# A change to a kernel

A Trainium2 kernel in Tile for eight cores. Each change is traced through the code before it is run; then its result is given, and at the end why.

## The inputs

From the reference program:

~~~python
D_MODEL = 1024
BATCH = 1
SEQ = 512
DEPTH = 1
HEAD_DIM = 64
BLK = 128
RMS_EPS = 1e-6
NSA_HEADS = 8
NSA_KV_GROUPS = 2
NSA_CMP_LEN = 32
NSA_CMP_STRIDE = 16
NSA_CMP_HIDDEN = 256
NSA_SLC_LEN = 64
NSA_N_SEL = 16
NSA_WINDOW = 512
DIL_CONFIGS = ((128, 1), (512, 4), (2048, 16))
DIL_HEADS_PER_GROUP = 4
DIL_HEADS = DIL_HEADS_PER_GROUP * len(DIL_CONFIGS)
D_FF = ((8 * D_MODEL // 3 + 127) // 128) * 128
Q_NSA = NSA_HEADS * HEAD_DIM
KV_NSA = NSA_KV_GROUPS * HEAD_DIM
GATE_NSA = NSA_HEADS * 3
QKV_DIL = DIL_HEADS * HEAD_DIM
IN_DIM = Q_NSA + 6 * KV_NSA + GATE_NSA + 3 * QKV_DIL + 2 * D_MODEL
DIL_OUT = DIL_HEADS_PER_GROUP * HEAD_DIM
kernel_name = "hybrid_nsa_dilated_macaron_block"
_drawn_inputs = setup_float32
def setup_float32(seed: int = 0) -> dict:
    key = jax.random.key(0)
    ks = iter(jax.random.split(key, 32))
    def w(shape, fan_in):
        return jax.random.normal(next(ks), (DEPTH,) + shape, jnp.float32) * fan_in ** -0.5
    def gain():
        return 1.0 + 0.01 * jax.random.normal(next(ks), (DEPTH, D_MODEL), jnp.float32)
    inp = {}
    inp["x"] = jax.random.normal(next(ks), (BATCH, SEQ, D_MODEL), jnp.float32)
    inp["ffn1_pre"] = gain()
    inp["ffn1_post"] = gain()
    inp["ffn1_w_gate"] = w((D_MODEL, D_FF), D_MODEL)
    inp["ffn1_w_up"] = w((D_MODEL, D_FF), D_MODEL)
    inp["ffn1_w_down"] = w((D_FF, D_MODEL), D_FF)
    inp["mix_pre"] = gain()
    inp["mix_post"] = gain()
    inp["w_in"] = w((D_MODEL, IN_DIM), D_MODEL)
    inp["nsa_pe_k"] = 0.1 * jax.random.normal(next(ks), (DEPTH, NSA_CMP_LEN, HEAD_DIM), jnp.float32)
    inp["nsa_w_ck1"] = w((NSA_CMP_LEN * HEAD_DIM, NSA_CMP_HIDDEN), NSA_CMP_LEN * HEAD_DIM)
    inp["nsa_w_ck2"] = w((NSA_CMP_HIDDEN, HEAD_DIM), NSA_CMP_HIDDEN)
    inp["nsa_pe_v"] = 0.1 * jax.random.normal(next(ks), (DEPTH, NSA_CMP_LEN, HEAD_DIM), jnp.float32)
    inp["nsa_w_cv1"] = w((NSA_CMP_LEN * HEAD_DIM, NSA_CMP_HIDDEN), NSA_CMP_LEN * HEAD_DIM)
    inp["nsa_w_cv2"] = w((NSA_CMP_HIDDEN, HEAD_DIM), NSA_CMP_HIDDEN)
    inp["w_nsa_o"] = w((Q_NSA, D_MODEL), Q_NSA)
    inp["w_dil_o"] = w((DIL_OUT, D_MODEL), DIL_OUT)
    inp["w_mix_out"] = w((D_MODEL, D_MODEL), D_MODEL)
    inp["ffn2_pre"] = gain()
    inp["ffn2_post"] = gain()
    inp["ffn2_w_gate"] = w((D_MODEL, D_FF), D_MODEL)
    inp["ffn2_w_up"] = w((D_MODEL, D_FF), D_MODEL)
    inp["ffn2_w_down"] = w((D_FF, D_MODEL), D_FF)
    return inp
def setup_float32(seed=0):
    import zlib
    import numpy as np
    out = dict(_drawn_inputs(seed))
    spreads = {}
    factors = {'ffn1_pre': 6.258,
     'ffn1_post': 8.0,
     'mix_pre': 5.249,
     'mix_post': 47.695,
     'nsa_pe_k': 8.0,
     'ffn2_pre': 64.0,
     'ffn2_post': 64.0,
     'nsa_pe_v': 8.0}
    for name, (base, spread) in spreads.items():
        noise = np.random.default_rng([zlib.crc32(name.encode()), seed]).standard_normal(out[name].shape)
        drawn = base * np.exp(spread * noise) if base else spread * noise
        out[name] = __import__('jax').numpy.asarray(drawn.astype(out[name].dtype))
    for name, factor in factors.items():
        out[name] = (out[name] * factor).astype(out[name].dtype)
    return out
def setup_inputs():
    return {k: jnp.asarray(v).astype(jnp.bfloat16) for k, v in setup_float32(0).items()}
~~~

## The kernel

This version passes the check below. Parts that the changes do not touch are left out, as marked.

~~~python
import numpy as np
import ml_dtypes
import concourse.bass as bass
from concourse import mybir
AF = mybir.ActivationFunctionType
ALU = mybir.AluOpType
AX = mybir.AxisListType
BF = mybir.dt.bfloat16
F32 = mybir.dt.float32
F16 = mybir.dt.float16
I32 = mybir.dt.int32
HS = 2.0 ** -6
G8 = [list(range(8))]
NEG = -1.0e30
# ... lines 15 to 17 left out
QN, KS, KW, KD0, QD, KD1, KD2, QKW = 0, 256, 512, 768, 1024, 1408, 1536, 1664
# ... lines 19 to 33 left out
def _consts():
    bf = ml_dtypes.bfloat16
    t = _tok()
    c0 = np.zeros((128, 128 + 1024 + 128), np.float32)
    c0[:, :128] = np.eye(128)
    for qb in range(2):
        tq = t[qb * 128:(qb + 1) * 128]
        m = np.where(t[None, :] <= tq[:, None], 0.0, NEG)
        for br in range(2):
# ... lines 43 to 48 left out
    c1 = np.zeros((2, 128, 1536), np.float32)
    for b in range(2):
# ... lines 51 to 54 left out
        g1 = np.where((do >= 0) & (do % 4 == 0), 0.0, NEG)
        g2 = np.where((do >= 0) & (do % 16 == 0), 0.0, NEG)
        c1[b, :, 256:384] = g1
        c1[b, :, 384:512] = g2
        dA = d + 256
# ... lines 60 to 96 left out
def kernel(tc, ins, outs):
    nc = tc.nc
    PE, DVE, ACT, POOL, SP = nc.tensor, nc.vector, nc.scalar, nc.gpsimd, nc.sync
    out = outs[0]
    pid = nc.partition_id()
    c0, c1, c2, c3 = _consts()
# ... lines 103 to 107 left out
    with ExitStack() as es:
        wp = es.enter_context(tc.sbuf_pool(name="w", bufs=1))
        sp = es.enter_context(tc.sbuf_pool(name="s", bufs=1))
        rp = es.enter_context(tc.sbuf_pool(name="r", bufs=2))
        pp = es.enter_context(tc.psum_pool(name="ps", bufs=1))
        def ps(tag, shape, dt=F32, bufs=2):
            return pp.tile(shape, dt, name="p_" + tag, tag=tag, bufs=bufs)
# ... lines 115 to 119 left out
        ident = wp.tile([128, 128], BF, name="ident")
        ACT.dma_start(out=ident[:], in_=dc0[:, 0:128])
        ident = ident[:]
# ... lines 123 to 134 left out
        def load(out, in_, ev=None):
# ... lines 136 to 139 left out
        def ffn_tiles(pre):
            return (wp.tile([128, 8, 352], BF, name=pre + "g", tag="fwg"), wp.tile([128, 8, 352], BF, name=pre + "u", tag="fwu"),
                    wp.tile([128, 3, 1024], BF, name=pre + "d", tag="fwd"))
        def load_gu(pre, W, ev=None):
            load(W[0][:], ins[pre + "_w_gate"][0].rearrange("(k p) c -> p k c", p=128), ev)
            load(W[1][:], ins[pre + "_w_up"][0].rearrange("(k p) c -> p k c", p=128), ev)
        def load_d(pre, W, ev=None):
            load(W[2][:, 0:2, :], ins[pre + "_w_down"][0, 0:256].rearrange("(k p) c -> p k c", p=128), ev)
            load(W[2][0:96, 2, :], ins[pre + "_w_down"][0, 256:352], ev)
        w1 = ffn_tiles("ffn1")
# ... lines 150 to 157 left out
        WT = [wp.tile([128, 8, 64 * len(c)], BF, name=f"wt{i}") for i, c in enumerate(WTc)]
        def load_wt(i, ev):
            for u, o in enumerate(WTc[i]):
                load(WT[i][:, :, 64 * u:64 * u + 64], win[:, :, bass.ds(o, 64)], ev)
        WV = wp.tile([128, 8, 323], BF, name="wv")
        def load_wv(ev):
            for d, o, n in ((0, kvo(3), 64), (64, kvo(5), 64), (128, dlo(2, 0), 64), (192, 1280 + 3 * pid, 3),
                            (195, dlo(2, 1), 64), (259, dlo(2, 2), 64)):
                load(WV[:, :, d:d + n], win[:, :, bass.ds(o, n)], ev)
# ... lines 167 to 171 left out
        QK = [sp.tile([68, QKW], F16, name=f"qk{h}") for h in range(2)]
        kc = sp.tile([65, 32], F16, name="kc")
        DVE.memset(kc[0:64, :], 0.0)
        cst = wp.tile([128, 1280], BF, name="cst")
        dm = wp.tile([128, 1536], BF, name="dm")
        def load_masks(ev):
            for h in range(2):
                load(QK[h][64:68, :], dc2[bass.ds(pid, 1), h].rearrange("a r c -> (a r) c"), ev)
            load(kc[64:65, :], dc3[:, :], ev)
            load(cst[:, 128:1280], dc0[:, 128:1280], ev)
            load(dm[:], dc1[bass.ds(pid % 2, 1)].rearrange("a p c -> (a p) c"), ev)
        WM = wp.tile([128, 8, 2, 128], BF, name="wm")
        wno = wp.tile([128, 8, 128], BF, name="wno")
        wmx = wp.tile([128, 8, 1024], BF, name="wmx")
# ... lines 186 to 191 stand in the diff
            for u in range(4):
                load(wmx[:, 2 * u:2 * u + 2], ins["w_mix_out"][0, 256 * u:256 * u + 256].rearrange("(k p) c -> p k c", p=128), ev)
        ones = wp.tile([128, 128], BF, name="ones")
        DVE.memset(ones[:], 1.0)
        epsr = wp.tile([1, 2, 2, 32], BF, name="epsr")
        for i, sc in enumerate((1.0, HS * HS)):
            v = 1024 * EPS * sc
# ... lines 199 to 204 left out
        for i in range(2):
            t = sp.tile([128, 32 + 512 + 4], F16, name=f"t2{i}")
            POOL.memset(t[:, 0:32], 0.0)
            POOL.memset(t[64:128, 540:548], 0.0)
            T2.append(t)
        def gains0():
            p = ps("t", [128, 8], BF)
            PE.transpose(p[:], gl0[:], ident[0:8, 0:8])
            DVE.tensor_copy(g0T[:], p[:])
        def gains():
            glt = ps("t", [128, 128], BF)
            PE.transpose(glt[:], gl[:], ident)
            DVE.tensor_scalar(out=gT[:], in0=glt[:, 0:48], scalar1=32.0 * RC[2], scalar2=None, op0=ALU.mult)
            for i in (1, 5):
                DVE.tensor_scalar(out=gT[:, 8 * i:8 * i + 8], in0=gT[:, 8 * i:8 * i + 8], scalar1=0.5, scalar2=None, op0=ALU.mult)
            for i in range(2):
                DVE.tensor_copy(T2[i][:, 0:32:2], glt[:, 48 + 16 * i:64 + 16 * i])
        gk = sp.tile([128, 2, 2, 32], BF, name="gk")
        POOL.memset(gk[:], 0.0)
        xT = [sp.tile([128, 8, 32], F32, name=f"xT{h}") for h in range(2)]
        def first_norm():
            sq = rp.tile([64, 1024], BF, name="xsq", tag="xsq", bufs=1)
            ss = rp.tile([64, 1], F32, name="xss")
            ACT.activation(sq[:], xs[:], AF.Square, accum_out=ss[:])
            DVE.tensor_scalar(out=ss[:], in0=ss[:], scalar1=1.0 / 1024, scalar2=EPS, op0=ALU.mult, op1=ALU.add)
            r = rsq(ss[:], 1, "x")
            xn = sp.tile([64, 1024], F16, name="xn")
            DVE.tensor_scalar(out=xn[:], in0=xs[:], scalar1=r[:], scalar2=RC[2], op0=ALU.mult, op1=ALU.mult)
            tp = ps("t", [128, 8, 64], F16)
            for d in range(8):
                PE.transpose(tp[:, d, :], xn[:, 128 * d:128 * d + 128], id16[0:64, 0:64])
            hs = []
            for h in range(2):
                hh = sp.tile([128, 8, 32], F16, name=f"ha{h}")
                DVE.tensor_tensor(out=hh[:], in0=tp[:, :, 32 * h:32 * h + 32], in1=bc_t(g0T[:]), op=ALU.mult)
                hs.append(hh)
            return hs
        def load_state():
            xp = ps("t", [128, 8, 64], BF)
            for d in range(8):
                PE.transpose(xp[:, d, :], xs[:, 128 * d:128 * d + 128], ident[0:64, 0:64])
            for h in range(2):
                DVE.tensor_copy(xT[h][:], xp[:, :, 32 * h:32 * h + 32])
        def bc_t(ap):
            return ap.unsqueeze(2).to_broadcast([128, 8, 32])
        def rsq(ss, n, nm):
            p = ss.shape[0]
            y, a, b = (rp.tile([p, n], F32, name=k + nm, tag=k) for k in ("ny", "na", "nb"))
            DVE.tensor_scalar(out=y[:].bitcast(I32), in0=ss.bitcast(I32), scalar1=-0.5, scalar2=float(0x5f3759df), op0=ALU.mult, op1=ALU.add)
            DVE.tensor_tensor(out=a[:], in0=y[:], in1=y[:], op=ALU.mult)
            DVE.tensor_tensor(out=b[:], in0=a[:], in1=ss, op=ALU.mult)
# ... lines 256 to 289 stand in the diff
            p = ps("mm", [128, 512])
            for _ in range(n):
                PE.matmul(p[:, 0:cols], ones[:], junk[:, 0:cols], start=True, stop=True)
        class Co:
            def __init__(self, g):
# ... lines 295 to 305 stand in the diff
                    self.step()
                return self.v
        def coll(out_ap, in_ap, stream, **kw):
# ... lines 309 to 312 left out
        def gather_h(hh, h, nm, dt):
            if nm[0] == "b":
                o = sp.tile([128, 8, 256], dt, name="hg" + nm)
                coll(o[:].rearrange("p k (r t) -> p k r t", t=32), hh[:], f"s{h}", repeat="R p k t -> S p k R t")
                return o
            o = sp.tile([128, 8, 8, 32], dt, name="hg" + nm, tag=f"hga{h}")
            coll(o[:].rearrange("p r k t -> p r (k t)"), hh[:].rearrange("p k t -> p (k t)"), f"s{h}", repeat="R p f -> S p R f")
            return o
        def ffn(hg, W, h, nm, dt, hook=None):
            wg, wu, wd = W
            hid = sp.tile([128, 3, 256], dt, name="hid" + nm, tag=f"hid{h}")
            for ct in range(3):
                m = 128 if ct < 2 else 96
                gu = ps("mm" if ct < 2 else "s", [128, 2, 256])
                for k in range(8):
                    mm = PE.matmul(gu[0:m, 0, :], wg[:, k, 128 * ct:128 * ct + m], hg[:, :, k, :], start=(k == 0), stop=(k == 7))
                    if hook and ct == 0 and k == 0:
                        hook(mm)
# ... lines 331 to 336 stand in the diff
                yield
            snd = sp.tile([128, 8, 8, 32], dt, name="sd" + nm, tag=f"sd{h}")
            def down(o, dp, cts):
                for e in range(2):
                    d = 2 * dp + e
# ... lines 342 to 344 left out
            def send(o, dp):
                ov = snd[:, :, 2 * dp:2 * dp + 2, :].rearrange("p s d t -> p d s t")
                iv = o[:].rearrange("p d (s t) -> p d s t", t=32)
                ACT.activation(ov, iv, AF.Copy)
            oo = [ps("mm", [128, 2, 256]) for _ in range(2)]
            for ct in range(2):
                for dp in range(2):
                    for e in range(2):
                        d = 2 * dp + e
                        PE.matmul(oo[dp][:, e, :], wd[:, ct, 128 * d:128 * d + 128], hid[:, ct, :], start=(ct == 0 and e == 0), stop=False)
            yield
            for dp in range(2):
# ... lines 357 to 369 stand in the diff
        def reduce(rcv, which, hook=None):
            f = ps("r", [128, 8, 32])
            for r in range(8):
                mm = PE.matmul(f[:].rearrange("p d t -> p (d t)"), id16[:] if which < 2 else ident, rcv[:, r, :], start=(r == 0), stop=(r == 7))
                if hook and r == 0:
# ... lines 375 to 391 stand in the diff
                    mm = PE.matmul(p[:], WT[i][:, k, :], hg[:, k, :], start=(k == 0), stop=(k == 7))
                    if hook and i == 2 and k == 0:
                        hook(mm)
                yield
                if i == 0:
                    evac(0, q[0:64, QN:QN + 256], p[0:64], 0.125)
                    evac(1, q[0:64, KS:KS + 256], p[64:128])
                elif i == 1:
                    evac(0, q[0:64, KW:KW + 256], p[0:64])
                    evac(1, q[0:64, KD0:KD0 + 256], p[64:128])
                else:
                    for kv in range(2):
                        src = p[64 * kv:64 * kv + 64].rearrange("p (c i) -> p c i", c=4)
                        b0 = 32 + 256 * h
                        d0 = T2[kv][0:64, b0:b0 + 256].rearrange("p (i c) -> p c i", c=4)
# ... lines 407 to 422 stand in the diff
                m = 128 if i < 2 else 64
                for k in range(8):
                    PE.matmul(p[0:m, i, :], WT[3 + i][:, k, :], ho[:, k, :], start=(k == 0), stop=(k == 7))
            yield
            evac(0, q[0:64, QD:QD + 128], p[0:64, 0], 0.125)
            evac(1, q[0:64, QD + 128:QD + 256], p[64:128, 0], 0.125)
# ... lines 429 to 439 stand in the diff
            for u in range(2):
                for k in range(8):
                    PE.matmul(p[:, u, :], WM[:, k, u, :], hg[:, k, :], start=(k == 0), stop=(k == 7))
                yield
            ACT.activation(MG[h][:], p[:], AF.Tanh, scale=0.5)
        vc = [None] * 2
        pe_sb = sp.tile([128, 2, 2], F32, name="pe_sb")
        def compress(h):
            n = 17 if h == 0 else 16
            st = 0 if h == 0 else 17 * 16
            hp = ps("mm", [128, 2, 2, n])
            for kv, w in enumerate((wck, wcv)):
                for hh in range(2):
# ... lines 453 to 458 stand in the diff
            else:
                src, nb, c_0 = hp[:], 16, 15
            u = rp.tile([128, 2, 2, nb], F32, name="cu", tag=f"cu{h}")
            DVE.tensor_tensor(out=u[:], in0=src, in1=pe_sb[:].unsqueeze(3).to_broadcast([128, 2, 2, nb]), op=ALU.add)
            a = rp.tile([128, 2, 2, nb], F32, name="ca", tag=f"ca{h}")
            DVE.scalar_tensor_tensor(out=a[:], in0=u[:], scalar=0.044715, in1=u[:], op0=ALU.mult, op1=ALU.mult)
            DVE.scalar_tensor_tensor(out=a[:], in0=a[:], scalar=1.0, in1=u[:], op0=ALU.add, op1=ALU.mult)
            th = rp.tile([128, 2, 2, nb], F32, name="cth", tag=f"cth{h}")
            ACT.activation(th[:], a[:], AF.Tanh, scale=0.7978845608028654)
            DVE.scalar_tensor_tensor(out=gk[:, :, :, c_0:c_0 + nb], in0=th[:], scalar=1.0, in1=u[:], op0=ALU.add, op1=ALU.mult)
            yield
            kp = ps("mm", [64, 64 + 64])
            nv = 16 if h == 0 else 32
            for hh in range(2):
# ... lines 473 to 508 stand in the diff
                    S = ps("s", [128, 2, 256])
# ... lines 510 to 614 stand in the diff
                vs = [Vt[0][:, 0, 128:192], Vt[0][:, 1, 128:192], Vo[0][:, 0:64], Vo[0][:, 64:128]]
            else:
                vs = [Vt[0][:, 0, 128:192], Vt[0][:, 1, 128:192], Vt[1][:, 0, 128:192], Vt[1][:, 1, 128:192],
                      Vo[0][:, 0:64], Vo[1][:, 0:64], Vo[0][:, 64:128], Vo[1][:, 64:128]]
# ... lines 619 to 645 stand in the diff
            f = ps("r", [128, 8, 32])
            for d in range(8):
                for r in range(8):
                    mm = PE.matmul(f[:, d, :], wmx[:, r, 128 * d:128 * d + 128], yr[:, r, :], start=(r == 0), stop=(r == 7))
                    if hook and d + r == 0:
                        hook(mm)
            return f
        def final(h):
            xb = sp.tile([128, 8, 32], BF, name=f"xb{h}")
            DVE.tensor_copy(xb[:], xT[h][:])
            tp = ps("t", [32, 1024], BF)
            for d in range(8):
                PE.transpose(tp[:, 128 * d:128 * d + 128], xb[:, d, :], ident)
            xo = sp.tile([32, 1024], BF, name=f"xo{h}")
            ACT.copy(xo[:], tp[:])
            xg = (wp.tile([32, 8, 1024], BF, name="xg0", tag="wmx") if h == 0 else sp.tile([32, 8, 1024], BF, name="xg1"))
            coll(xg[:], xo[:], f"s{h}", repeat="R p f -> S p R f")
# ... lines 663 to 675 stand in the diff
                load_wt(i, ev)
        def g2(ev):
            load_wv(ev)
            load_masks(ev)
# ... lines 680 to 778 stand in the diff
~~~

## The check

Each version is built for the chip and then run in the instruction-level simulator with its race detector on. The run must end, and the outputs must be finite and agree with the reference within bounds. A version can fail by a data race, a semaphore race, a deadlock, NaN or inf, wrong values, a read of memory that it has not written, or a refusal by the build. The simulator fills memory that was never written with NaN and refuses most reads of bytes that still belong to an earlier tile. Tile gives a tile its slot at its first write; tiles of one tag take their slots in the order in which the code first writes them, while other ready work may be reordered; a deadlock over slots is found when the kernel is built. The race detector takes semaphore waits and drains, with what follows from them, as order. Queue order serves between TensorE's matmuls and transposes, except in the row-tile case below; on another engine it does not order a compute instruction's write after an earlier compute instruction's read, whatever the distance. It also counts as data races, when nothing orders them, two engines on one PSUM bank and 32-partition quadrant, reads included; two matmuls from different row tiles of one tiling mode into one bank and quadrant; and two Pool instructions in which different Q7 cores both read or both write the same 16 partitions, the cores being counted from each operand's start partition. A wait on an engine's compute instruction covers its earlier compute instructions. Most reads of SBUF or PSUM bytes last written under another tensor's name are refused, padding included.

## Change 1, to the kernel above

~~~diff
--- before.py
+++ after.py
@@ -186,6 +186,7 @@
         def load_wm(ev):
             for u in range(2):
                 load(WM[:, :, u, :], win[:, :, bass.ds(3608 + 1024 * u + pid * 128, 128)], ev)
+        def load_wno(ev):
             load(wno[0:64], ins["w_nsa_o"][0].rearrange("(h d) c -> d h c", d=64), ev)
             load(wno[64:128, 0:4], ins["w_dil_o"][0].rearrange("(h d) c -> d h c", d=64), ev)
         def load_wmx(ev):
@@ -256,34 +257,50 @@
             DVE.scalar_tensor_tensor(out=a[:], in0=b[:], scalar=RC[1] / RC[2], in1=b[:], op0=ALU.add, op1=ALU.mult)
             DVE.scalar_tensor_tensor(out=y[:], in0=a[:], scalar=RC[0] / RC[2], in1=y[:], op0=ALU.add, op1=ALU.mult)
             return y
-        def rstd(src, nm, kind=0):
+        def squares(src, nm):
             sq = rp.tile([128, 8, 32], BF, name="sq" + nm, tag="sq")
             ACT.activation(sq[:], src, AF.Square)
-            yield
+            return sq
+        def total(sq, kind=0):
             ss = ps("r", [128, 32])
             for i in range(2):
                 PE.matmul(ss[:], ones[0:1, :], epsr[:, kind, i, :], start=(i == 0), stop=False)
             for d in range(8):
                 PE.matmul(ss[:], ones[:], sq[:, d, :], start=False, stop=(d == 7))
-            return rsq(ss[:], 32, nm)
+            return ss
         def gmul(src, gi, nm):
             t = rp.tile([128, 8, 32], F32, name="gm" + nm, tag="gm")
             DVE.tensor_tensor(out=t[:], in0=src, in1=bc_t(gT[:, 8 * gi:8 * gi + 8]), op=ALU.mult)
             return t
         def bc_d(r):
             return r[:].unsqueeze(1).to_broadcast([128, 8, 32])
-        def pre_norm(h, gi, nm, dt):
-            r = yield from rstd(xT[h][:], nm)
-            g = gmul(xT[h][:], gi, nm)
-            hh = sp.tile([128, 8, 32], dt, name="h" + nm)
-            DVE.tensor_tensor(out=hh[:], in0=g[:], in1=bc_d(r), op=ALU.mult)
-            return hh
+        after = {}
         def post_norm(h, f, gi, nm, kind=0):
-            r = yield from rstd(f, nm, kind)
+            sq = squares(f, nm)
             g = gmul(f, gi, nm)
+            yield
+            ss = total(sq, kind)
+            yield
+            r = rsq(ss[:], 32, nm)
             y = rp.tile([128, 8, 32], F32, name="y" + nm, tag="yy", bufs=1)
             DVE.tensor_tensor(out=y[:], in0=g[:], in1=bc_d(r), op=ALU.mult)
             DVE.tensor_tensor(out=xT[h][:], in0=xT[h][:], in1=y[:], op=ALU.add)
+        def mid(h, which, f, gi, nm, dt, hook=None, kind=0):
+            if which is not None:
+                f = reduce(f, which, hook)
+                yield
+            yield from post_norm(h, f[:], gi, "p" + nm, kind)
+            sq = squares(xT[h][:], nm)
+            g = gmul(xT[h][:], gi + 1, nm)
+            yield
+            ss = total(sq)
+            yield
+            r = rsq(ss[:], 32, nm)
+            hh = sp.tile([128, 8, 32], dt, name="h" + nm)
+            ev = DVE.tensor_tensor(out=hh[:], in0=g[:], in1=bc_d(r), op=ALU.mult)
+            if nm in after:
+                after[nm](ev)
+            return gather_h(hh, h, nm, dt)
         junk = wp.tile([128, 512], BF, name="junk")
         DVE.memset(junk[:], 1.0)
         def warm(n, cols=512):
@@ -295,11 +312,11 @@
                 self.g, self.v, self.done = g, None, False
             def step(self, n=1):
                 for _ in range(n):
-                    if not self.done:
-                        try:
-                            next(self.g)
-                        except StopIteration as e:
-                            self.v, self.done = e.value, True
+                    assert not self.done
+                    try:
+                        next(self.g)
+                    except StopIteration as e:
+                        self.v, self.done = e.value, True
                 return self
             def end(self):
                 while not self.done:
@@ -331,6 +348,7 @@
                 yield
                 for k in range(8):
                     PE.matmul(gu[0:m, 1, :], wu[:, k, 128 * ct:128 * ct + m], hg[:, :, k, :], start=(k == 0), stop=(k == 7))
+                yield
                 sg = rp.tile([128, 256], F32, name="sg" + nm, tag="sg")
                 ACT.activation(sg[0:m], gu[0:m, 0, :], AF.Silu)
                 DVE.scalar_tensor_tensor(out=hid[0:m, ct, :], in0=gu[0:m, 1, :], scalar=HS if dt is F16 else 1.0, in1=sg[0:m], op0=ALU.mult, op1=ALU.mult)
@@ -357,13 +375,15 @@
                 for e in range(2):
                     d = 2 * dp + e
                     PE.matmul(oo[dp][:, e, :], wd[0:96, 2, 128 * d:128 * d + 128], hid[0:96, 2, :], start=False, stop=(e == 1))
+            yield
+            for dp in range(2):
                 send(oo[dp], dp)
             yield
             for dp in range(2, 4):
                 o = ps("s", [128, 2, 256])
                 down(o, dp, range(3))
+                yield
                 send(o, dp)
-                yield
             rcv = sp.tile([128, 8, 256], dt, name="rc" + nm, tag=f"rc{h}")
             coll(rcv[:], snd[:].rearrange("p s d t -> p s (d t)"), f"s{h}", rearrange="R p S f -> S p R f")
             return rcv
@@ -375,17 +395,15 @@
                     hook(mm)
             return f
         Vt, Vo, TG, MG = [None] * 2, [None] * 2, [None] * 2, [None] * 2
+        def evac(i, dst, src, scale=None):
+            if i % 2 == 0:
+                ACT.activation(dst, src, AF.Copy, scale=1.0 if scale is None else scale)
+            elif scale is not None:
+                DVE.tensor_scalar(out=dst, in0=src, scalar1=scale, scalar2=None, op0=ALU.mult)
+            else:
+                DVE.tensor_copy(dst, src)
         def proj(hg, h, hook=None):
-            ho = sp.tile([128, 8, 128], F16, name=f"ho{h}")
-            DVE.tensor_copy(ho[:], hg[:, :, bass.ds((pid % 2) * 128, 128)])
             q = QK[h]
-            def evac(i, dst, src, scale=None, off=0):
-                if i % 2 == 0:
-                    ACT.activation(dst, src, AF.Copy, scale=1.0 if scale is None else scale)
-                elif scale is not None:
-                    DVE.tensor_scalar(out=dst, in0=src, scalar1=scale, scalar2=None, op0=ALU.mult)
-                else:
-                    DVE.tensor_copy(dst, src)
             for i in range(2, -1, -1):
                 p = ps("mm", [128, 256])
                 for k in range(8):
@@ -407,16 +425,21 @@
                         evac(kv, d0, src)
                         d1 = T2[kv][64:128, b0 - 1:b0 + 255].rearrange("p (i c) -> p c i", c=4)
                         evac(kv + 1, d1, src)
+                yield
             Vt[h] = sp.tile([128, 2, 192], BF, name=f"v{h}")
             TG[h] = sp.tile([128, 2, 3], F32, name=f"tg{h}")
+            ho = sp.tile([128, 8, 128], F16, name=f"ho{h}")
             for blk in range(2):
                 p = ps("mm", [128, 195])
                 for k in range(8):
                     PE.matmul(p[:], hg[:, k, 128 * blk:128 * blk + 128], WV[:, k, 0:195], start=(k == 0), stop=(k == 7))
                 yield
+                if blk == 0:
+                    DVE.tensor_copy(ho[:], hg[:, :, bass.ds((pid % 2) * 128, 128)])
                 evac(blk, Vt[h][:, blk, :], p[:, 0:192])
                 ACT.activation(TG[h][:, blk, 0:2], p[:, 193:195], AF.Tanh, scale=0.5)
                 ACT.activation(TG[h][:, blk, 2:3], p[:, 192:193], AF.Tanh, scale=0.5)
+                yield
             Vo[h] = sp.tile([128, 128], BF, name=f"vo{h}")
             p = ps("mm", [128, 3, 128])
             for i in range(3):
@@ -429,11 +452,12 @@
             evac(0, q[0:64, QD + 256:QD + 384], p[0:64, 1], 0.125)
             evac(1, q[0:64, KD1:KD1 + 128], p[64:128, 1])
             evac(0, q[0:64, KD2:KD2 + 128], p[0:64, 2])
+            yield
             p = ps("mm", [128, 128])
             for k in range(8):
                 PE.matmul(p[:], ho[:, k, :], WV[:, k, 195:323], start=(k == 0), stop=(k == 7))
+            yield
             evac(1, Vo[h][:], p[:])
-            yield
         def merge_gates(hg, h):
             MG[h] = sp.tile([128, 2, 256], F32, name=f"mg{h}")
             p = ps("mm", [128, 2, 256])
@@ -453,6 +477,7 @@
                     for lp in range(16):
                         PE.matmul(hp[:, kv, hh, :], w[:, lp, 128 * hh:128 * hh + 128],
                                   T2[kv][:, st + 2 * lp: st + 2 * lp + 16 * (n - 1) + 1:16], start=(lp == 0), stop=(lp == 15))
+            yield
             if h == 0:
                 DVE.tensor_copy(pe_sb[:], hp[:, :, :, 0])
                 src, nb, c_0 = hp[:, :, :, 2:17], 15, 0
@@ -473,36 +498,33 @@
                 PE.matmul(kp[0:64, 0:nb], wc2[:, 0, hh, :], gk[:, 0, hh, c_0:c_0 + nb], start=(hh == 0), stop=(hh == 1))
             for hh in range(2):
                 PE.matmul(kp[0:nv, 64:128], gk[:, 1, hh, 0:nv], wc2[:, 1, hh, :], start=(hh == 0), stop=(hh == 1))
+            yield
             DVE.tensor_scalar(out=kc[0:64, c_0:c_0 + nb], in0=kp[0:64, 0:nb], scalar1=0.5, scalar2=None, op0=ALU.mult)
             vc[h] = sp.tile([nv, 64], BF, name=f"vc{h}")
             DVE.tensor_scalar(out=vc[h][:], in0=kp[0:nv, 64:128], scalar1=0.5, scalar2=None, op0=ALU.mult)
-            yield
         osb = [sp.tile([128, 256], BF, name=f"osb{h}") for h in range(2)]
         for h in range(2):
             POOL.memset(osb[h][64:128, 128:256], 0.0)
-        def attn_nsa(h):
-            q = QK[h]
-            nk = 256 * (h + 1)
-            ncb = 16 if h == 0 else 32
-            nblk = 2 * (h + 1)
-            PTs = sp.tile([128, 2 * nblk, 256], BF, name=f"pt{h}")
-            PTc = sp.tile([ncb, 256], BF, name=f"ptc{h}")
-            nm = rp.tile([128, 2, 3], F32, name="nm", tag="nm")
-            den = rp.tile([128, 2, 3], F32, name="den", tag="den")
-            sc = rp.tile([128, 2, 3], F32, name="sc", tag="sc")
-            P = [rp.tile([128, 2, 512], BF, name="P", tag="P") for _ in range(2)]
-            Pc = [rp.tile([128, 32], BF, name="Pc", tag="Pc") for _ in range(2)]
-            qsl = [slice(QN + 128 * qb, QN + 128 * qb + 128) for qb in range(2)]
-            def mx(out, in_):
-                DVE.tensor_reduce(out=out, in_=in_, axis=AX.X, op=ALU.max, negate=True)
-            def weights(b, c):
-                DVE.tensor_scalar(out=den[:, b, c], in0=den[:, b, c], scalar1=1e-30, scalar2=None, op0=ALU.max)
-                DVE.reciprocal(sc[:, b, c], den[:, b, c])
-                DVE.scalar_tensor_tensor(out=sc[:, b, c], in0=TG[h][:, b, c], scalar=1.0, in1=sc[:, b, c], op0=ALU.add, op1=ALU.mult)
+        qsl = [slice(QN + 128 * qb, QN + 128 * qb + 128) for qb in range(2)]
+        AT = [{} for _ in range(2)]
+        def mx(out, in_):
+            DVE.tensor_reduce(out=out, in_=in_, axis=AX.X, op=ALU.max, negate=True)
+        def weights(h, b, c):
+            den, sc = AT[h]["den"], AT[h]["sc"]
+            DVE.tensor_scalar(out=den[:, b, c], in0=den[:, b, c], scalar1=1e-30, scalar2=None, op0=ALU.max)
+            DVE.reciprocal(sc[:, b, c], den[:, b, c])
+            DVE.scalar_tensor_tensor(out=sc[:, b, c], in0=TG[h][:, b, c], scalar=1.0, in1=sc[:, b, c], op0=ALU.add, op1=ALU.mult)
+        def nsa_scores(h):
+            q, a, nk = QK[h], AT[h], 256 * (h + 1)
+            for k in ("nm", "den", "sc"):
+                a[k] = rp.tile([128, 2, 3], F32, name=k, tag=k)
+            a["P"] = P = [rp.tile([128, 2, 512], BF, name="P", tag="P") for _ in range(2)]
             def scale_p(qb):
-                weights(slice(qb, qb + 1), slice(0, 2))
+                weights(h, slice(qb, qb + 1), slice(0, 2))
                 for br in range(2):
-                    DVE.tensor_scalar(out=P[qb][:, br, 0:nk], in0=P[qb][:, br, 0:nk], scalar1=sc[:, qb, br:br + 1], scalar2=0.25, op0=ALU.mult, op1=ALU.mult)
+                    DVE.tensor_scalar(out=P[qb][:, br, 0:nk], in0=P[qb][:, br, 0:nk], scalar1=a["sc"][:, qb, br:br + 1], scalar2=0.25, op0=ALU.mult, op1=ALU.mult)
+            def exp(S, qb, br):
+                ACT.activation(P[qb][:, br, 0:nk], S, AF.Exp, bias=a["nm"][:, qb, br:br + 1], accum_out=a["den"][:, qb, br:br + 1])
             for qb in range(2):
                 qs = qsl[qb]
                 if h == 0:
@@ -510,105 +532,114 @@
                     PE.matmul(S[:].rearrange("p a b -> p (a b)"), ident, cst[:, 128 + qb * 512:128 + qb * 512 + 512], start=True, stop=False)
                     PE.matmul(S[:, 0], q[0:65, qs], q[0:65, KS:KS + 256], start=False, stop=False)
                     PE.matmul(S[:, 1], q[0:65, qs], q[0:65, KW:KW + 256], start=False, stop=True)
-                    mx(nm[:, qb, 0:2], S[:])
+                    yield
+                    mx(a["nm"][:, qb, 0:2], S[:])
                     for br in range(2):
-                        ACT.activation(P[qb][:, br, 0:nk], S[:, br], AF.Exp, bias=nm[:, qb, br:br + 1], accum_out=den[:, qb, br:br + 1])
-                    scale_p(qb)
+                        exp(S[:, br], qb, br)
                     yield
                 else:
+                    Ss = []
                     for br in range(2):
                         S = ps("s", [128, 512])
                         ko = KS if br == 0 else KW
                         PE.matmul(S[:, 0:256], q[0:65, qs], QK[0][0:65, ko:ko + 256], start=True, stop=True)
                         PE.matmul(S[:, 256:512], ident, cst[:, 128 + (2 * qb + br) * 256:128 + (2 * qb + br + 1) * 256], start=True, stop=False)
                         PE.matmul(S[:, 256:512], q[0:65, qs], q[0:65, ko:ko + 256], start=False, stop=True)
-                        mx(nm[:, qb, br:br + 1], S[:])
-                        ACT.activation(P[qb][:, br, 0:nk], S[:], AF.Exp, bias=nm[:, qb, br:br + 1], accum_out=den[:, qb, br:br + 1])
-                        if br == 1:
-                            scale_p(qb)
-                        yield
-            Sc = ps("r", [128, 2, ncb])
+                        Ss.append(S)
+                    yield
+                    for br in range(2):
+                        mx(a["nm"][:, qb, br:br + 1], Ss[br][:])
+                        exp(Ss[br][:], qb, br)
+                    yield
+            for qb in range(2):
+                scale_p(qb)
+                yield
+        def nsa_cmp(h):
+            q, a, ncb = QK[h], AT[h], (16, 32)[h]
+            nm, den, sc = a["nm"], a["den"], a["sc"]
+            a["Pc"] = Pc = [rp.tile([128, 32], BF, name="Pc", tag="Pc") for _ in range(2)]
+            Sc = ps("mm", [128, 2, ncb])
             for qb in range(2):
                 mo = 128 + 1024 + (2 * h + qb) * 32
                 PE.matmul(Sc[:, qb], ident, cst[:, mo:mo + ncb], start=True, stop=False)
                 PE.matmul(Sc[:, qb], q[0:65, qsl[qb]], kc[0:65, 0:ncb], start=False, stop=True)
+            yield
             mx(nm[:, :, 2], Sc[:])
             DVE.tensor_scalar(out=nm[:, :, 2], in0=nm[:, :, 2], scalar1=1.0e20, scalar2=None, op0=ALU.min)
             for qb in range(2):
                 ACT.activation(Pc[qb][:, 0:ncb], Sc[:, qb], AF.Exp, bias=nm[:, qb, 2:3], accum_out=den[:, qb, 2:3])
-            weights(slice(0, 2), 2)
+            yield
+            weights(h, slice(0, 2), 2)
             for qb in range(2):
                 DVE.tensor_scalar(out=Pc[qb][:, 0:ncb], in0=Pc[qb][:, 0:ncb], scalar1=sc[:, qb, 2:3], scalar2=0.25, op0=ALU.mult, op1=ALU.mult)
             yield
-            for br in range(2):
-                for k2 in range(h + 1):
+            a["PTc"] = PTc = sp.tile([ncb, 256], BF, name=f"ptc{h}")
+            ptcp = ps("t", [ncb, 256], BF)
+            for qb in range(2):
+                PE.transpose(ptcp[:, 128 * qb:128 * qb + 128], Pc[qb][:, 0:ncb], ident)
+            yield
+            DVE.tensor_copy(PTc[:], ptcp[:])
+        def nsa_out(h):
+            a, nblk = AT[h], 2 * (h + 1)
+            PTs = sp.tile([128, 2 * nblk, 256], BF, name=f"pt{h}")
+            for k2 in range(h + 1):
+                for br in range(2):
                     ptp = ps("t", [128, 2, 256], BF)
                     for qb in range(2):
                         for kk in range(2):
                             kb = 2 * k2 + kk
-                            PE.transpose(ptp[:, kk, 128 * qb:128 * qb + 128], P[qb][:, br, 128 * kb:128 * kb + 128], ident)
+                            PE.transpose(ptp[:, kk, 128 * qb:128 * qb + 128], a["P"][qb][:, br, 128 * kb:128 * kb + 128], ident)
+                    yield
                     i = br * nblk + 2 * k2
-                    (DVE.tensor_copy if (br + k2) % 2 == 0 else ACT.copy)(PTs[:, i:i + 2, :], ptp[:])
+                    (ACT.copy if br else DVE.tensor_copy)(PTs[:, i:i + 2, :], ptp[:])
                     yield
-            ptcp = ps("t", [ncb, 256], BF)
-            for qb in range(2):
-                PE.transpose(ptcp[:, 128 * qb:128 * qb + 128], Pc[qb][:, 0:ncb], ident)
-            DVE.tensor_copy(PTc[:], ptcp[:])
-            yield
             o = ps("r", [64, 256])
             for i in range(2 * nblk):
                 br, kb = i // nblk, i % nblk
                 PE.matmul(o[:], Vt[kb // 2][:, kb % 2, 64 * br:64 * br + 64], PTs[:, i, :], start=(i == 0), stop=False)
-            PE.matmul(o[:], vc[h][:], PTc[:], start=False, stop=True)
+            PE.matmul(o[:], vc[h][:], a["PTc"][:], start=False, stop=True)
+            yield
             ACT.copy(osb[h][0:64, :], o[:])
-            yield
         def attn_dil(h):
-            q = QK[h]
-            n = 512 * (h + 1)
+            q, q0 = QK[h], QK[0]
             nm = rp.tile([128, 2], F32, name="dnm", tag="dnm")
             den = rp.tile([128, 2], F32, name="dden", tag="dden")
-            P = sp.tile([128, n], BF, name=f"dP{h}")
+            P = sp.tile([128, 512 * (h + 1)], BF, name=f"dP{h}")
             Q = lambda g: q[0:68, QD + 128 * g:QD + 128 * g + 128]
             Ss = []
             if h == 0:
+                terms = [[(0, 256, 0, q, KD0), (256, 128, 1, q, KD1), (384, 128, 2, q, KD2)]]
+            else:
+                terms = [[(0, 256, 0, q0, KD0), (256, 256, 0, q, KD0)],
+                         [(0, 128, 1, q0, KD1), (128, 128, 1, q, KD1), (256, 128, 2, q0, KD2), (384, 128, 2, q, KD2)]]
+            for u in range(h + 1):
                 S = ps("s", [128, 512])
-                PE.matmul(S[:], ident, dm[:, 0:512], start=True, stop=False)
-                PE.matmul(S[:, 0:256], Q(0), q[0:68, KD0:KD0 + 256], start=False, stop=False)
-                PE.matmul(S[:, 256:384], Q(1), q[0:68, KD1:KD1 + 128], start=False, stop=False)
-                PE.matmul(S[:, 384:512], Q(2), q[0:68, KD2:KD2 + 128], start=False, stop=True)
+                o = 512 * (h + u)
+                PE.matmul(S[:], ident, dm[:, o:o + 512], start=True, stop=False)
+                for i, (c, n, g, kt, ko) in enumerate(terms[u]):
+                    PE.matmul(S[:, c:c + n], Q(g), kt[0:68, ko:ko + n], start=False, stop=(i == len(terms[u]) - 1))
                 Ss.append(S)
-            else:
-                q0 = QK[0]
-                for u in range(2):
-                    S = ps("s", [128, 512])
-                    PE.matmul(S[:], ident, dm[:, 512 + 512 * u:1024 + 512 * u], start=True, stop=False)
-                    if u == 0:
-                        PE.matmul(S[:, 0:256], Q(0), q0[0:68, KD0:KD0 + 256], start=False, stop=False)
-                        PE.matmul(S[:, 256:512], Q(0), q[0:68, KD0:KD0 + 256], start=False, stop=True)
-                    else:
-                        PE.matmul(S[:, 0:128], Q(1), q0[0:68, KD1:KD1 + 128], start=False, stop=False)
-                        PE.matmul(S[:, 128:256], Q(1), q[0:68, KD1:KD1 + 128], start=False, stop=False)
-                        PE.matmul(S[:, 256:384], Q(2), q0[0:68, KD2:KD2 + 128], start=False, stop=False)
-                        PE.matmul(S[:, 384:512], Q(2), q[0:68, KD2:KD2 + 128], start=False, stop=True)
-                    Ss.append(S)
+            yield
             for u in range(h + 1):
-                DVE.tensor_reduce(out=nm[:, u:u + 1], in_=Ss[u][:], axis=AX.X, op=ALU.max, negate=True)
+                mx(nm[:, u:u + 1], Ss[u][:])
             if h == 1:
                 DVE.tensor_tensor(out=nm[:, 0:1], in0=nm[:, 0:1], in1=nm[:, 1:2], op=ALU.min)
             for u in range(h + 1):
                 ACT.activation(P[:, 512 * u:512 * u + 512], Ss[u][:], AF.Exp, bias=nm[:, 0:1], accum_out=den[:, u:u + 1])
+            yield
             if h == 1:
                 DVE.tensor_tensor(out=den[:, 0:1], in0=den[:, 0:1], in1=den[:, 1:2], op=ALU.add)
             DVE.tensor_scalar(out=den[:, 0:1], in0=den[:, 0:1], scalar1=1e-30, scalar2=None, op0=ALU.max)
             DVE.reciprocal(den[:, 1:2], den[:, 0:1])
             DVE.tensor_scalar(out=P[:], in0=P[:], scalar1=den[:, 1:2], scalar2=0.5, op0=ALU.mult, op1=ALU.mult)
+            yield
             nb = 4 * (h + 1)
             PT = sp.tile([128, nb, 128], BF, name=f"dpt{h}")
-            yield
             for u in range(h + 1):
                 ptp = ps("t", [128, 4, 128], BF)
                 for i in range(4):
                     PE.transpose(ptp[:, i, :], P[:, 512 * u + 128 * i:512 * u + 128 * i + 128], ident)
+                yield
                 (DVE.tensor_copy if u == 0 else ACT.copy)(PT[:, 4 * u:4 * u + 4, :], ptp[:])
                 yield
             if h == 0:
@@ -619,27 +650,24 @@
             o = ps("r", [64, 128])
             for i in range(nb):
                 PE.matmul(o[:], vs[i], PT[:, i, :], start=(i == 0), stop=(i == nb - 1))
+            yield
             DVE.tensor_copy(osb[h][64:128, 0:128], o[:])
-            yield
         def gather_o(h):
             og = sp.tile([128, 8, 256], BF, name=f"og{h}")
             coll(og[:], osb[h][:], f"s{h}", repeat="R p f -> S p R f")
             return og
-        def out_proj(og, h, hook):
-            yn = ps("mm", [128, 256])
-            yd = ps("mm", [128, 256])
+        def out_proj(og, h, hook=None):
+            yy = ps("mm", [128, 2, 256])
             for r in range(8):
-                mm = PE.matmul(yn[:], wno[0:64, r, :], og[0:64, r, :], start=(r == 0), stop=(r == 7))
+                PE.matmul(yy[:, 0, :], wno[0:64, r, :], og[0:64, r, :], start=(r == 0), stop=(r == 7))
             for b in range(2):
                 for j in range(4):
-                    PE.matmul(yd[:, 128 * b:128 * b + 128], wno[64:128, j, :], og[64:128, 2 * j + b, 0:128], start=(j == 0), stop=(j == 3))
+                    PE.matmul(yy[:, 1, 128 * b:128 * b + 128], wno[64:128, j, :], og[64:128, 2 * j + b, 0:128], start=(j == 0), stop=(j == 3))
+            yield
             y = sp.tile([128, 8, 32], BF, name=f"ysb{h}")
-            with tc.high_priority():
-                a = rp.tile([128, 256], F32, name="ya", tag="ya", bufs=1)
-                bb = rp.tile([128, 256], F32, name="yb", tag="yb", bufs=1)
-                DVE.scalar_tensor_tensor(out=a[:], in0=MG[h][:, 0, :], scalar=1.0, in1=yn[:], op0=ALU.add, op1=ALU.mult)
-                DVE.scalar_tensor_tensor(out=bb[:], in0=MG[h][:, 1, :], scalar=1.0, in1=yd[:], op0=ALU.add, op1=ALU.mult)
-                DVE.tensor_tensor(out=y[:].rearrange("p a b -> p (a b)"), in0=a[:], in1=bb[:], op=ALU.add)
+            a = rp.tile([128, 2, 256], F32, name="ya", tag="ya", bufs=1)
+            DVE.scalar_tensor_tensor(out=a[:], in0=MG[h][:], scalar=1.0, in1=yy[:], op0=ALU.add, op1=ALU.mult)
+            DVE.tensor_tensor(out=y[:].rearrange("p a b -> p (a b)"), in0=a[:, 0], in1=a[:, 1], op=ALU.add)
             yr = sp.tile([128, 8, 32], BF, name=f"yr{h}")
             coll(yr[:], y[:], f"s{h}", rearrange="R p S f -> S p R f")
             yield
@@ -663,13 +691,13 @@
             ov = out[0].rearrange("(h i j c) d -> h j c i d", h=2, i=2, j=32, c=4)[h]
             for c in range(4):
                 SP.dma_start(out=ov[:, c], in_=xg[:, 2 * c:2 * c + 2, :])
-        order = es.enter_context(tc.manual_schedule(engines={mybir.EngineType.PE, mybir.EngineType.SP}))
-        warm(14)
-        gains0()
-        H0 = [gather_h(hh, h, f"a{h}", F16) for h, hh in enumerate(first_norm())]
-        load_state()
-        load_d("ffn1", w1)
-        load_wt(2, None)
+        ET = mybir.EngineType
+        C = {}
+        def run(plan):
+            for w in plan.split():
+                k, n = w.rstrip("0123456789*"), w.lstrip("abcdefghijklmnopqrstuvwxyzABCDEFGHIJKLMNOPQRSTUVWXYZ_")
+                C[k].end() if n == "*" else C[k].step(int(n or 1))
+        w2 = ffn_tiles("ffn2")
         def g1(ev):
             load_gl(ev)
             for i in (1, 0, 3, 4, 5):
@@ -680,99 +708,59 @@
         def g3(ev):
             load_wc(0, ev)
             load_wc(1, ev)
+            load_wm(ev)
         def g4(ev):
-            load_wm(ev)
+            load_wno(ev)
             load_wmx(ev)
         def g5(ev):
             load_gu("ffn2", w2, ev)
             load_d("ffn2", w2, ev)
-        w2 = ffn_tiles("ffn2")
-        def mid(h, which, f, gi, nm, dt, hook=None, kind=0):
-            with tc.high_priority():
-                if which is not None:
-                    f = reduce(f, which, hook)
-            for g in (post_norm(h, f[:], gi, "p" + nm, kind), pre_norm(h, gi + 1, nm, dt)):
-                while True:
-                    try:
-                        with tc.high_priority():
-                            next(g)
-                    except StopIteration as e:
-                        hh = e.value
-                        break
-                    yield
-            return gather_h(hh, h, nm, dt)
-        rA = Co(ffn(H0[0], w1, 0, "a0", F16, g1)).end()
-        fB = Co(ffn(H0[1], w1, 1, "a1", F16)).step(1)
-        gains()
-        fB.step(2)
-        mA = Co(mid(0, 0, rA, 1, "b0", F16, g2, 1)).step(1)
-        fB.step(1)
-        mA.step(1)
-        fB.step(3)
-        hA = mA.end()
-        rB = fB.end()
-        pA = Co(proj(hA, 0, g3)).step(2)
-        mB = Co(mid(1, 1, rB, 1, "b1", F16, None, 1)).step(1)
-        pA.step(2)
-        mB.step(1)
-        pA.step(3)
-        hB = mB.end()
-        pA.end()
-        cA, nA, dA = Co(compress(0)), Co(attn_nsa(0)), Co(attn_dil(0))
-        cA.step(1)
-        nA.step(2)
-        dA.step(1)
-        cA.end()
-        nA.step(1)
-        pB = Co(proj(hB, 1, g4)).step(1)
-        nA.step(2)
-        dA.step(1)
-        pB.step(1)
-        nA.end()
-        dA.end()
-        ogA = gather_o(0)
-        pB.end()
-        cB, nB, dB = Co(compress(1)), Co(attn_nsa(1)), Co(attn_dil(1))
-        cB.step(1)
-        nB.step(2)
-        gA, gB = Co(merge_gates(hA, 0)), Co(merge_gates(hB, 1))
-        gA.end()
-        cB.end()
-        nB.step(2)
-        oA = Co(out_proj(ogA, 0, g5)).step(1)
-        dB.step(1)
-        nB.step(1)
-        gB.step(1)
-        nB.step(2)
-        fA = oA.end()
-        nB.step(2)
-        mA = Co(mid(0, None, fA, 3, "c0", BF)).step(1)
-        dB.step(2)
-        nB.step(1)
-        mA.step(1)
-        dB.end()
-        nB.end()
-        ogB = gather_o(1)
-        h2A = mA.end()
-        gB.end()
-        oB = Co(out_proj(ogB, 1, None)).step(1)
-        fA = Co(ffn(h2A, w2, 0, "c0", BF)).step(1)
-        fB = oB.end()
-        mB = Co(mid(1, None, fB, 3, "c1", BF)).step(1)
-        fA.step(2)
-        mB.step(1)
-        fA.step(3)
-        h2B = mB.end()
-        rA = fA.end()
-        fB = Co(ffn(h2B, w2, 1, "c1", BF)).step(2)
-        def last(h, r):
-            yield from post_norm(h, reduce(r, 2 + h)[:], 5, f"pc{h}")
-            yield
-            final(h)
-        lA = Co(last(0, rA)).step(1)
-        fB.step(1)
-        lA.step(1)
-        fB.step(3)
-        lA.end()
-        rB = fB.end()
-        Co(last(1, rB)).end()
+        after["b1"] = g4
+        with tc.manual_schedule(engines={ET.PE, ET.SP}):
+            warm(20)
+            gains0()
+            warm(5)
+            H0 = [gather_h(hh, h, f"a{h}", F16) for h, hh in enumerate(first_norm())]
+            load_state()
+            warm(10)
+            load_d("ffn1", w1)
+            load_wt(2, None)
+            rA = Co(ffn(H0[0], w1, 0, "a0", F16, g1)).end()
+        with tc.manual_schedule(engines={ET.PE, ET.SP, ET.DVE, ET.Activation}):
+            C["f"] = Co(ffn(H0[1], w1, 1, "a1", F16))
+            C["m"] = Co(mid(0, 0, rA, 1, "b0", F16, g2, 1))
+            run("f")
+            gains()
+            run("f f f m f m f m f m f f f m m* f*")
+            hA, rB = C["m"].v, C["f"].v
+            warm(6)
+            C.update(p=Co(proj(hA, 0, g3)), m=Co(mid(1, 1, rB, 1, "b1", F16, None, 1)), s=Co(nsa_scores(0)), c=Co(compress(0)),
+                     g=Co(merge_gates(hA, 0)), d=Co(attn_dil(0)), x=Co(nsa_cmp(0)), o=Co(nsa_out(0)))
+            run("p2 p m p p m p p m s p m p s s p p m s p m* p*")
+            hB = C["m"].v
+            C.update(P=Co(proj(hB, 1)), S=Co(nsa_scores(1)), K=Co(compress(1)), G=Co(merge_gates(hB, 1)), D=Co(attn_dil(1)),
+                     X=Co(nsa_cmp(1)), O=Co(nsa_out(1)))
+            run("c s s d c d g g* P c d c* x o o o P o x d P x d P K x x* d d* o o*")
+            ogA = gather_o(0)
+            C["y"] = Co(out_proj(ogA, 0, g5))
+            run("P P K K K* P S P S y P S y P P S P P* S S* D y*")
+            C["m"] = Co(mid(0, None, C["y"].v, 3, "c0", BF))
+            run("m O m O D X O m O X D O O X D O D O D D m X X* m* O O* D D*")
+            ogB = gather_o(1)
+            h2A = C["m"].v
+            run("G*")
+            warm(4)
+            C.update(f=Co(ffn(h2A, w2, 0, "c0", BF)), y=Co(out_proj(ogB, 1)))
+            run("f y y f f f y*")
+            C["m"] = Co(mid(1, None, C["y"].v, 3, "c1", BF))
+            run("m f m f m f f f m f m* f*")
+            h2B, rA = C["m"].v, C["f"].v
+            def last(h, r):
+                f = reduce(r, 2 + h)
+                yield
+                yield from post_norm(h, f[:], 5, f"pc{h}")
+                yield
+                final(h)
+            C.update(f=Co(ffn(h2B, w2, 1, "c1", BF)), l=Co(last(0, rA)))
+            run("f f f l f l f l f l f l* f*")
+            Co(last(1, C["f"].v)).end()
~~~

### Trace

1. Hunks in order.
- `load_wno` is split from `load_wm`.
- `rstd`/`pre_norm` become `squares`, `total` and a staged `mid` (tags sq, gm, r, ny/na/nb, yy); `after` hooks a load onto a DVE instruction.
- `Co.step` asserts not done.
- `ffn` gains yields around evacuations (PSUM mm, s).
- `evac` is hoisted, `ho` is copied later, and `proj` and `compress` gain yields.
- `attn_nsa` is split into `nsa_scores`, `nsa_cmp`, `nsa_out` sharing `AT[h]`; Sc moves from tag r to mm.
- `attn_dil` is table driven.
- `out_proj` merges `yn`, `yd` into one `yy` [128,2,256] in mm, and `ya`, `yb` into one `ya`.
- The driver becomes `run` plans; DVE and ACT are also ordered by hand after the first ffn.

2. Do the plans overstep the new `assert not self.done`? Steps per generator, from the yields:
- `ffn`: 3 per ct gives 9, then oo part, oo end, sends, dp 2, dp 3, end, so 15.
- `mid`: 6 with a reduce, 5 without.
- `proj`: 2·3 + 2·2 + 3 yields, so 14.
- `compress` 4, `merge_gates` 3, `nsa_scores` 7, `nsa_cmp` 5, `nsa_out` 6 or 10, `attn_dil` 7 or 9, `out_proj` 3, `last` 5.

First plan: f reaches 10 and m 5 before `m* f*`. Second: p 12, m 5 before the stars. For half 0, d reaches 6 before `d*` and o 5 before `o*`. P takes 4 in that plan, then 5 to 12 before `P*`. Half 1: D takes one step, then 7 more before `D*`; O takes 9 before `O*`; X takes 4 before `X*`. The last plan has f at 7 and l at 4. No assertion fires.

3. Are values read before their producers are issued? `s` first runs after p7; the KS and KW evacuations are p6 and p4. `scale_p` runs at s5 and s6, after TG is written at p8 and p10. `x` follows `c*`, so kc is written. `o` step 5 reads `a["PTc"]`, and `x*` stands before it. K1 follows P2, which writes T2 for half 1. `gather_o(0)` follows `d*` and `o*`, so both parts of `osb[0]` exist. The order of producers holds.

4. Can PSUM slots close a cycle now that PE, DVE and ACT are all in code order? Each tag has two slots. In mm:
- P1's `p` is live with `kp` (c3), which c4 reads; then `Sc` (x1) joins `p`; P2 empties `p`; x2 empties `Sc`; P3 comes after that.
- K1's `hp` is live with P5's `p`; P6 and K2 empty them.
- `yy` (y1) is live with P9's `p`; y2 empties `yy`, P10 the other, and only then does P11 allocate.
- Later, f1's `gu` and the second `yy` are two, and y2 empties `yy` before f4.
- `oo` takes both slots at ffn step 10, and no other mm writer comes before its sends.

In t the peak is D4's `ptp` with O7's, emptied by D5 and O8. In s, S1 takes two and S2 empties both before S3; D1 follows `S*`. In r, `f` is emptied by the first norm step before the next `ss` is needed as a third tile. Slots come from a free pool, so two live at most closes the deadlock question.

5. SBUF tags. `P` has two tiles per half and two slots: half 0's last transposes are o1 and o3, and half 1 first writes at S2, which is later. `nm`, `den`, `sc` have one tile per half. `w2` is created before `load_d("ffn1", w1)`, but a slot is given at first write, and w2's first write is in `g5`, hooked to the first `wmx` matmul of `out_proj`. That is after the w1 reads.

6. Weights in time: `load_wm` is in `g3`, issued at p1, ahead of `merge_gates`. `g4` (wno, wmx) fires from `after["b1"]` at the end of the second `mid`, before y1. The body of `load` is left out; in issue order each load precedes its reader.

7. `out_proj` merges two accumulators. Old lines: `yn = ps("mm", [128, 256])` and `yd = ps("mm", [128, 256])`, two tiles, hence two banks. New line: `yy = ps("mm", [128, 2, 256])`, 2·256·4 = 2048 bytes, exactly one bank.

First question: does a later `start=True` damage `yy[:, 0, :]`? It clears bits, not data, and that group ended at r = 7; the same holds for b = 0 when b = 1 starts. The sums would survive.

8. Second question: which rows of the array do the two groups use?
- `PE.matmul(yy[:, 0, :], wno[0:64, r, :], og[0:64, r, :], ...)` has K = 64 at start partition 0: row tile 0 of the 64-row mode.
- `PE.matmul(yy[:, 1, 128 * b:128 * b + 128], wno[64:128, j, :], og[64:128, 2 * j + b, 0:128], ...)` has K = 64 at start partition 64: row tile 64 of the same mode.

Both write 128 output partitions, so all four quadrants of the one bank. The r = 7 matmul (columns 0 to 255) is followed directly by b = 0, j = 0 (columns 256 to 383), with no wait between them. The PSUM page of the Trainium skill says different row tiles may not access one bank at the same time, that software must order them, and that disjoint columns do not help: it gives error 1004 at four or more columns. Here there are 256 and 128.

9. Does anything order them? Both are on PE; the check accepts TensorE queue order "except across row tiles". Tile gives two TensorE instructions queue order only and asks for one PSUM tile per row tile. The new `yield` falls after both groups, and no engine reads between them. Nothing orders the pair, in half 0 and again in half 1.

10. Is this shape already elsewhere? `total` mixes `ones[0:1, :]` (K = 1) with K = 128, and `nsa_out` mixes K = 128 with `vc[h]` (K = 16 or 32). Those pair a small tile with the full array, a different tiling mode, with no second row tile. Scores use K = 65 and 128, which need the full row range. Only `yy` has two row tiles of one mode in one bank.

11. Remaining `out_proj` operands: `in0=MG[h][:]` in SBUF and `in1=yy[:]` in PSUM, both [128,2,256] fp32, one PSUM input; legal. `ya` is 2048 bytes, as `ya` plus `yb` were.

12. Weighing: the build should find its schedule, since step counts and slots close. At the first y1 the two row tiles meet in `yy`'s bank unordered, whatever DVE and ACT do. That is expected to be reported as a data race before any value is compared; a slot deadlock through the builder's treatment of the manual order is the lesser possibility.

Verdict before the run: it fails with a data race (chance of passing: 5 in 100).

### Result

The version failed with a data race.

~~~text
concourse.bass_interp.WorkerRaceCondition: Worker process crashed during simulation: 2 (exit code 1), 3 (exit code 1), 5 (exit code 1), 7 (exit code 1)
Worker 2 raised bass_rust.PsumBankConflict: PSUM bank conflict (core 1): PE WRITE(p_mm_1114) and the earlier PE WRITE(p_mm_1114) both use PSUM bank 1, partitions 0-31, and nothing orders them: the earlier instruction is PE instruction #1132 and engine PE is only synchronized with PE instructions through #1088. PSUM collision: two Tensor Engine matmuls from different row tiles (stationary operands at SBUF partitions 0 and 64, tiling mode 64x128) write the same PSUM bank quadrant (partitions 0-127 and 0-127) without ordering. The PE array runs different row tiles of one tiling mode concurrently; [cut]
Prior Instruction I-1122 :  PE Matmult out=[dt.float32@p_mm_1114_set:[[512, 128], [1, 256]]] in=[dt.bfloat16@og0_1049_set+1792:[[2048, 64], [1, 256]], dt.bfloat16@wno_146_set+896:[[1024, 64], [1, 128]]] start_tensor_calc=False stop_tensor_calc=True tile_size=(64, 128) tile_position=(0, 0) ldweights=False  layer=timed_kernel
Current Instruction I-1123 :  PE Matmult out=[dt.float32@p_mm_1114_set+256:[[512, 128], [1, 128]]] in=[dt.bfloat16@og0_1049_set+131072:[[2048, 64], [1, 128]], dt.bfloat16@wno_146_set+65536:[[1024, 64], [1, 128]]] start_tensor_calc=True stop_tensor_calc=False tile_size=(64, 128) tile_position=(64, 0) ldweights=False  layer=timed_kernel
Prior Instruction Traceback:
File "kernel.py", line 746, in kernel
run("P P K K K* P S P S y P S y P P S P P* S S* D y*")
File "kernel.py", line 699, in run
C[k].end() if n == "*" else C[k].step(int(n or 1))
File "kernel.py", line 317, in step
next(self.g)
File "kernel.py", line 662, in out_proj
~~~

## Trying a fix

Step 8 found it: I-1122 is `yn`'s old group at r = 7, I-1123 the other at b = 0, j = 0, row tiles 0 and 64 in `p_mm_1114`. The repair needs two banks; tag r is empty at both y1 steps, whereas mm also holds P9's or f1's tile.

~~~diff
--- before.py
+++ after.py
@@ -658,14 +658,16 @@
             return og
         def out_proj(og, h, hook=None):
-            yy = ps("mm", [128, 2, 256])
+            yn = ps("mm", [128, 256])
+            yd = ps("r", [128, 256])
             for r in range(8):
-                PE.matmul(yy[:, 0, :], wno[0:64, r, :], og[0:64, r, :], start=(r == 0), stop=(r == 7))
+                PE.matmul(yn[:], wno[0:64, r, :], og[0:64, r, :], start=(r == 0), stop=(r == 7))
             for b in range(2):
                 for j in range(4):
-                    PE.matmul(yy[:, 1, 128 * b:128 * b + 128], wno[64:128, j, :], og[64:128, 2 * j + b, 0:128], start=(j == 0), stop=(j == 3))
+                    PE.matmul(yd[:, 128 * b:128 * b + 128], wno[64:128, j, :], og[64:128, 2 * j + b, 0:128], start=(j == 0), stop=(j == 3))
             yield
             y = sp.tile([128, 8, 32], BF, name=f"ysb{h}")
             a = rp.tile([128, 2, 256], F32, name="ya", tag="ya", bufs=1)
-            DVE.scalar_tensor_tensor(out=a[:], in0=MG[h][:], scalar=1.0, in1=yy[:], op0=ALU.add, op1=ALU.mult)
+            DVE.scalar_tensor_tensor(out=a[:, 0], in0=MG[h][:, 0, :], scalar=1.0, in1=yn[:], op0=ALU.add, op1=ALU.mult)
+            DVE.scalar_tensor_tensor(out=a[:, 1], in0=MG[h][:, 1, :], scalar=1.0, in1=yd[:], op0=ALU.add, op1=ALU.mult)
             DVE.tensor_tensor(out=y[:].rearrange("p a b -> p (a b)"), in0=a[:, 0], in1=a[:, 1], op=ALU.add)
             yr = sp.tile([128, 8, 32], BF, name=f"yr{h}")
~~~

`yn` and `yd` are live together, so they lie in different banks, and the row tiles may overlap in time. Tag mm keeps its count of two. In tag r, `yd` is the only live tile from y1 to y2; y2 reads it before y3 writes `f`. Four tags of two banks still make eight. The arithmetic is that of the old two-instruction form. The main risk is a later fault that this race hid, above all in the last plans. Chance of passing: 83 in 100.

The patched version passed the check.

The run confirms that separate banks for `yn` and `yd` close the race and that the slots of tags mm and r suffice in these plans; the patched version was not run on a chip. It cures the fault and adds no order. It gives up the one-bank accumulator and its single DVE instruction, but keeps the merged `ya`. The try's "mm also holds P9's" is false at half 0's y1: in `y P S y`, P9 follows y1.

## Why change 1 failed

The deciding rule is in the PSUM page of the Trainium skill: different row tiles may not access one bank at the same time, and software must order them. Before the change, `yn` and `yd` had a tile each, hence a bank each.

A chip would be harmed: the page measured error 1004 for such writes at four or more columns. This kernel on a chip: not run.

The trace in hindsight. Steps 7 to 9 decided it: their one bank, two row tiles and missing wait hold.

Step 8 is false in saying the page states "that disjoint columns do not help": its disjoint-column measurement is for different engines; for row tiles it says one bank and quadrant.

Step 10 is false in "Scores use K = 65 and 128": `attn_dil` also uses K = 68 (`q[0:68, ...]`).

The slot traces of step 4 recount correctly. The build produced a program, so the failing version had no slot deadlock. Its same pair in half 1 was not reported; the patched version separates both. Step 6 rested on the left-out body of `load`; the patched version keeps those loads and passes.

To carry over. When two PSUM accumulators are merged into one bank, compare the start partitions of the operands of the matmuls that fill them: matmuls from different row tiles of one tiling mode that write the same 32-partition quadrant of the bank need separate banks, or a wait or an explicit drain between them, even with disjoint columns.
